# A change to a kernel

A Trainium2 kernel in Tile. Each change is traced through the code before it is run; then its result is given, and at the end why.

## The inputs

From the reference program:

~~~python
D_MODEL = 1024
BATCH = 1
SEQ = 2048
DEPTH = 1
D_MIX = D_MODEL
D_SSM = D_MIX // 2
D_CONV = D_MIX - D_SSM
SSM_GROUP = 16
N_SSM_GROUPS = D_SSM // SSM_GROUP
SSM_STATE = 64
CONV_HEAD_DIM = 64
N_CONV_HEADS = D_CONV // CONV_HEAD_DIM
CONV_WIDTH = 3
D_IN_PROJ = D_SSM + 3 * D_CONV
D_FF = 4 * D_MODEL
RMS_EPS = 1e-6
DT_MIN = 1e-3
DT_MAX = 1e-1
kernel_name = "hymba_s5_shortconv_sandwich_block"
_first_inputs = setup_inputs
_narrow_inputs = setup_inputs
~~~

The reference program's inputs, by name, type and shape:

~~~text
x: float32 [1, 2048, 1024]
g_pre_mix: float32 [1, 1024]
w_in: float32 [1, 1024, 2048]
lam_re: float32 [1, 32, 64]
lam_im: float32 [1, 32, 64]
log_dt: float32 [1, 32]
b_re: float32 [1, 32, 64, 16]
b_im: float32 [1, 32, 64, 16]
c_re: float32 [1, 32, 16, 64]
c_im: float32 [1, 32, 16, 64]
d_skip: float32 [1, 32, 16]
w_glu: float32 [1, 512, 512]
conv_w: float32 [1, 3, 512]
g_ssm_out: float32 [1, 512]
g_conv_out: float32 [1, 512]
w_out: float32 [1, 1024, 1024]
g_post_mix: float32 [1, 1024]
g_pre_mlp: float32 [1, 1024]
w_up: float32 [1, 1024, 4096]
w_down: float32 [1, 4096, 1024]
g_post_mlp: float32 [1, 1024]
~~~

## The kernel

This version passes the check below. Parts that the changes do not touch are left out, as marked.

~~~python
import math
from contextlib import ExitStack
import concourse.bass as bass
import concourse.tile as tile
from concourse import mybir
from concourse._compat import with_exitstack
from concourse.masks import make_identity
F32 = mybir.dt.float32
F32R = mybir.dt.float32r
BF16 = mybir.dt.bfloat16
I32 = mybir.dt.int32
AF = mybir.ActivationFunctionType
ALU = mybir.AluOpType
PSUM = bass.MemoryType.PSUM
DRAM = bass.MemoryType.DRAM
P = 128
LINE = 16
D = 1024
L = 2048
DM = 512
NG = 32
NS = 64
GH = 16
DFF = 4096
EPS = 1e-6
TC = 8
NCH = L // TC
BLK = 512
HALF = 1024
CB = BLK // TC
MAGIC = 1.5 * 2.0**23
# ... lines 32 to 34 left out
EXP_C = [1.0 / math.factorial(k) for k in range(1, 8)]
SIN_C = [(-1.0) ** k / math.factorial(2 * k + 1) for k in range(1, 7)]
COS_C = [(-1.0) ** k / math.factorial(2 * k) for k in range(1, 8)]
# ... lines 38 to 41 left out
TWO_PI_BELOW = 6.283185
GELU_A = 1.0 / 0.044715
GELU_S = 2.0 * math.sqrt(2.0 / math.pi) * 0.044715
# ... lines 45 to 74 left out
):
    nc = tc.nc
    V, A, G, T = nc.vector, nc.scalar, nc.gpsimd, nc.tensor
    def mm3(ps, lhs, rhs, start, stop):
        (lh, ll), (rh, rl) = lhs, rhs
        T.matmul(ps, lh, rh, start=start, stop=False)
        T.matmul(ps, lh, rl, start=False, stop=False)
        T.matmul(ps, ll, rh, start=False, stop=stop)
    ctx.enter_context(tc.manual_schedule(engines={mybir.EngineType.PE, mybir.EngineType.Pool}))
    const = ctx.enter_context(tc.tile_pool(name="const", bufs=1))
    dram = ctx.enter_context(tc.tile_pool(name="dram", bufs=1, space=DRAM))
    ident = const.tile([P, P], F32, name="ident")
    make_identity(nc, ident)
    ones = const.tile([P, P], F32, name="ones")
    G.memset(ones, 1.0)
    nhalf = const.tile([P, 8], F32, name="nhalf")
    G.memset(nhalf, -0.5)
    gpm = const.tile([P, 8], F32, name="gpm")
    nc.scalar.dma_start(out=gpm, in_=g_pre_mix)
    warm = const.tile([P, 1], F32, name="warm")
    A.activation(warm, nhalf[:, 0:1], AF.Square)
    rho = const.tile([P, 16], F32, name="rho")
    ztail = const.tile([P, 4, 2], F32, name="ztail")
    G.memset(ztail, 0.0)
    u_d = [dram.tile([8, P, NCH], F32, name=f"u_d{q}") for q in range(4)]
    y_d = [dram.tile([8, P, NCH], F32, name=f"y_d{q}") for q in range(4)]
    yc_d = [dram.tile([P, L], F32, name=f"yc_d{i}") for i in range(4)]
    x1_d = [dram.tile([P, D], F32, name=f"x1_d{t}") for t in range(16)]
    hn_d = [[dram.tile([P, 4, 512], F32, name=f"hn_d{h}{t}") for t in range(4)] for h in range(2)]
    hs_d = [{j: dram.tile([P, 4, 512], F32, name=f"hs_d{h}{j}") for j in (1, 3, 4, 6, 7)} for h in range(2)]
    hid_d = [{j: [dram.tile([P, 512], F32, name=f"hid_d{h}{j}{q}") for q in range(16)] for j in range(1, 8)}
             for h in range(2)]
    def rstd(dst, src, n, inv, tmp):
        G.tensor_scalar(tmp[:, :n], src, inv, EPS, op0=ALU.mult, op1=ALU.add)
        G.tensor_tensor(dst, tmp[:, :n], nhalf[:, :n], op=ALU.pow)
    pa = ExitStack()
    pl = ExitStack()
    prm = pl.enter_context(tc.tile_pool(name="prm", bufs=1, reuse_waits="tile"))
    ssm = pl.enter_context(tc.tile_pool(name="ssm", bufs=1, reuse_waits="tile"))
    act = pa.enter_context(tc.tile_pool(name="act", bufs=1, side="right", reuse_waits="tile"))
    psA = pa.enter_context(tc.tile_pool(name="psA", bufs=1, space=PSUM))
    def ps_tile(tag, shape=(P, BLK)):
        return psA.tile(list(shape), F32, name=tag, bufs={"mm": 4, "S": 1, "Y": 1, "pr": 2}[tag])
    def wrk():
        return act.tile([P, BLK], F32, name="wrk", bufs=6)
    def raw_tile():
        return act.tile([P, BLK], F32, name="raw", bufs=6)
    xt_v = xt.rearrange("(k p) t -> p k t", p=P)
    xb = {}
    rb = act.tile([P, 4, BLK], F32, name="rb", bufs=1)
    sqa = {}
    def load_x_k(blk, k, sums):
        raw = raw_tile()
        nc.sync.dma_start(out=raw, in_=xt_v[:, k, blk * BLK:(blk + 1) * BLK])
        h = act.tile([P, BLK], F32R, name="xh", bufs=16)
        l = act.tile([P, BLK], F32R, name="xl", bufs=16)
        A.activation(h, raw, AF.Copy, scale=gpm[:, k:k + 1])
        V.scalar_tensor_tensor(l, raw, gpm[:, k:k + 1], h.bitcast(F32), op0=ALU.mult, op1=ALU.subtract)
        xb.setdefault(blk, {})[k] = (h, l)
        if sums:
            sum_x_k(blk, k, raw)
        return raw
    def sum_x_k(blk, k, raw):
        if k == 0:
            sqa[blk] = wrk()
            A.activation(sqa[blk], raw, AF.Square)
        else:
            s = wrk()
            A.activation(s, raw, AF.Square)
            (G if blk == 0 else V).tensor_tensor(sqa[blk], sqa[blk], s, op=ALU.add)
    def split(dst_h, dst_l, raw, eng):
        A.activation(dst_h, raw, AF.Copy)
        eng.tensor_tensor(dst_l, raw, dst_h.bitcast(F32), op=ALU.subtract)
    def load_w(src, eng):
        raw = raw_tile()
        nc.sync.dma_start(out=raw, in_=src)
        h = act.tile([P, DM], F32R, name="wh", bufs=8)
        l = act.tile([P, DM], F32R, name="wl", bufs=8)
        split(h, l, raw, eng)
        return h, l
    def load_cv(ct):
        a, b = (load_w(w_cv[ct][:, j, :], V) for j in range(2))
        return [(w[0][:, P * k:P * k + P], w[1][:, P * k:P * k + P]) for w in (a, b) for k in range(4)]
    def proj(ps, w, blk):
        for k in range(8):
            mm3(ps, w[k], xb[blk][k], k == 0, k == 7)
    pss = {}
    def rho_ss(blk):
        p = ps_tile("pr", (P, 4))
        for t in range(4):
            T.matmul(p[:, t:t + 1], sqa[blk][:, t * P:(t + 1) * P], ones[:, 0:1], start=True, stop=True)
        tmp = act.tile([P, 4], F32, name="rtmp", bufs=3)
        V.tensor_scalar(tmp, p, 1.0 / D, EPS, op0=ALU.mult, op1=ALU.add)
        G.tensor_tensor(rho[:, 4 * blk:4 * blk + 4], tmp, nhalf[:, :4], op=ALU.pow)
        rho_dg(blk)
    dgs = {}
    def rho_dg(blk):
        dgs[blk] = []
        for t in range(4):
            dg = act.tile([P, P], F32, name="dg", bufs=4)
            G.tensor_scalar(dg, ident, rho[:, 4 * blk + t:4 * blk + t + 1], 1.0, op0=ALU.mult, op1=ALU.mult)
            dgs[blk].append(dg)
    def rho_bc(blk):
        p = ps_tile("pr")
        for t in range(4):
            T.matmul(p[:, t * P:(t + 1) * P], ones, dgs[blk][t], start=True, stop=True)
        A.activation(rb[:, blk, :], p, AF.Copy)
    def u_out(q, blk, ps):
        ut = wrk().rearrange("p (s c) -> p s c", s=8)
        V.tensor_tensor(ut, ps.rearrange("p (c s) -> p s c", s=8),
                        rb[:, blk, :].rearrange("p (c s) -> p s c", s=8), op=ALU.mult)
        nc.sync.dma_start(out=u_d[q][:, :, blk * CB:(blk + 1) * CB].rearrange("s p c -> p s c"), in_=ut)
    def big():
        return ssm.tile([P, 2, NCH], F32, name="big", bufs=7)
    NP = 48
    def t16(name):
        return prm.tile([P, NP], F32, name=name, tag="pv", bufs=18)
    def tmp16():
        return prm.tile([P, NP], F32, name="ptmp", bufs=8)
    def vexp(dst, src, scale=1.0):
        xs = tmp16()
        V.tensor_scalar(xs, src, scale, 88.7, op0=ALU.mult, op1=ALU.min)
        V.tensor_scalar(xs, xs, -88.0, None, op0=ALU.max)
        k = tmp16()
        V.tensor_scalar(k, xs, 1.0 / math.log(2.0), MAGIC, op0=ALU.mult, op1=ALU.add)
        V.tensor_scalar(k, k, MAGIC, 127.0, op0=ALU.subtract, op1=ALU.min)
# ... lines 201 to 203 left out
        q = tmp16()
        V.tensor_scalar(q, r, EXP_C[6], None, op0=ALU.mult)
        for i in range(5, -1, -1):
            V.scalar_tensor_tensor(q, q, EXP_C[i], r, op0=ALU.add, op1=ALU.mult)
        ki = prm.tile([P, NP], I32, name="ki", bufs=1)
        V.tensor_scalar(ki, k, 127.0, float(2**23), op0=ALU.add, op1=ALU.mult)
        V.scalar_tensor_tensor(dst, q, 1.0, ki.bitcast(F32), op0=ALU.add, op1=ALU.mult)
    pm = {}
    def ssm_params():
        ld = lambda ap, n: cl(ap, n)
        def cl(ap, name, shape=(P, NP)):
            t = prm.tile(list(shape), F32, name=name)
            nc.sync.dma_start(out=t, in_=ap)
            return t
# ... lines 218 to 231 left out
        V.tensor_tensor(lrdt, lr, dt, op=ALU.mult)
        w = t16("w")
        V.tensor_tensor(w, li, dt, op=ALU.mult)
        mag = t16("mag")
        vexp(mag, lrdt)
        r8 = prm.tile([P, NP], F32, name="r8")
        vexp(r8, lrdt, 8.0)
        wh = t16("whi")
        V.tensor_scalar(wh.bitcast(I32), w.bitcast(I32), -4096, None, op0=ALU.bitwise_and)
        wl = t16("wlo")
        V.tensor_tensor(wl, w, wh, op=ALU.subtract)
        t1 = t16("t1")
        V.tensor_scalar(t1, wh, INV_C1, None, op0=ALU.mult)
        n1 = tmp16()
        V.tensor_scalar(n1, t1, MAGIC, MAGIC, op0=ALU.add, op1=ALU.subtract)
        f1 = t16("f1")
        V.tensor_tensor(f1, t1, n1, op=ALU.subtract)
        e = t16("e")
        V.tensor_scalar(e, w, INV_C3, None, op0=ALU.mult)
        V.scalar_tensor_tensor(e, wl, INV_C2, e, op0=ALU.mult, op1=ALU.add)
        V.scalar_tensor_tensor(e, wh, INV_C2, e, op0=ALU.mult, op1=ALU.add)
        V.scalar_tensor_tensor(e, wl, INV_C1, e, op0=ALU.mult, op1=ALU.add)
        al = t16("al")
        n2 = tmp16()
        V.tensor_tensor(al, f1, e, op=ALU.add)
        V.tensor_scalar(n2, al, MAGIC, MAGIC, op0=ALU.add, op1=ALU.subtract)
        V.tensor_tensor(f1, f1, n2, op=ALU.subtract)
        V.tensor_tensor(al, f1, e, op=ALU.add)
        h = t16("h")
        V.tensor_scalar(h, al, math.pi, None, op0=ALU.mult)
        z = t16("z")
        V.tensor_tensor(z, h, h, op=ALU.mult)
        sp = tmp16()
        V.tensor_scalar(sp, z, SIN_C[5], None, op0=ALU.mult)
        for i in range(4, -1, -1):
            V.scalar_tensor_tensor(sp, sp, SIN_C[i], z, op0=ALU.add, op1=ALU.mult)
        sh = t16("sh")
        V.scalar_tensor_tensor(sh, sp, 1.0, h, op0=ALU.add, op1=ALU.mult)
        cp = tmp16()
        V.tensor_scalar(cp, z, COS_C[6], None, op0=ALU.mult)
        for i in range(5, -1, -1):
            V.scalar_tensor_tensor(cp, cp, COS_C[i], z, op0=ALU.add, op1=ALU.mult)
        sn = t16("sn")
        V.scalar_tensor_tensor(sn, cp, 1.0, sh, op0=ALU.add, op1=ALU.mult)
        V.tensor_scalar(sn, sn, 2.0, None, op0=ALU.mult)
        cs = t16("cs")
        V.tensor_tensor(cs, sh, sh, op=ALU.mult)
        V.tensor_scalar(cs, cs, -2.0, 1.0, op0=ALU.mult, op1=ALU.add)
        pr = prm.tile([P, NP, 9], F32, name="powr")
        pi = prm.tile([P, NP, 9], F32, name="powi")
# ... lines 282 to 285 left out
        for m in (1, 2, 4):
# ... lines 287 to 290 left out
            ta = ssm.tile([P, NP, 4], F32, name="ta", tag="big", bufs=7)
            tb = ssm.tile([P, NP, 4], F32, name="tb", tag="big", bufs=7)
# ... lines 293 to 295 left out
            ta = ssm.tile([P, NP, 4], F32, name="ta", tag="big", bufs=7)
            tb = ssm.tile([P, NP, 4], F32, name="tb", tag="big", bufs=7)
# ... lines 298 to 302 left out
        V.tensor_tensor(den, lr, lr, op=ALU.mult)
        V.tensor_tensor(d2, li, li, op=ALU.mult)
        V.tensor_tensor(den, den, d2, op=ALU.add)
        V.reciprocal(den, den)
        nr = t16("nr")
        V.tensor_scalar(nr, pr[:, :, 1], 1.0, None, op0=ALU.subtract)
        ni = pi[:, :, 1]
        cr_ = t16("coefr")
# ... lines 311 to 313 left out
        V.tensor_tensor(ta_, nr, lr, op=ALU.mult)
        V.tensor_tensor(tb_, ni, li, op=ALU.mult)
        V.tensor_tensor(ta_, ta_, tb_, op=ALU.add)
        V.tensor_tensor(cr_, ta_, den, op=ALU.mult)
        tc_ = tmp16()
        td_ = tmp16()
        V.tensor_tensor(tc_, ni, lr, op=ALU.mult)
        V.tensor_tensor(td_, nr, li, op=ALU.mult)
        V.tensor_tensor(tc_, tc_, td_, op=ALU.subtract)
        V.tensor_tensor(ci_, tc_, den, op=ALU.mult)
        yield
        Bbr = prm.tile([P, 16, GH], F32, name="bbr")
        Bbi = prm.tile([P, 16, GH], F32, name="bbi")
        Bs = prm.tile([P, NG, GH], F32, name="bs")
        crb = cr_[:, :16].unsqueeze(2).to_broadcast([P, 16, GH])
        cib = ci_[:, :16].unsqueeze(2).to_broadcast([P, 16, GH])
        tA = ssm.tile([P, NG, GH], F32, name="tA", tag="big", bufs=7)
        tB = ssm.tile([P, NG, GH], F32, name="tB", tag="big", bufs=7)
        a16, b16 = tA[:, :16], tB[:, :16]
        G.tensor_tensor(a16, Br, crb, op=ALU.mult)
        G.tensor_tensor(b16, Bi, cib, op=ALU.mult)
        G.tensor_tensor(Bbr, a16, b16, op=ALU.subtract)
        G.tensor_tensor(a16, Bi, crb, op=ALU.mult)
        G.tensor_tensor(b16, Br, cib, op=ALU.mult)
        G.tensor_tensor(Bbi, a16, b16, op=ALU.add)
# ... lines 339 to 342 left out
        wr = prm.tile([P, 16, 8], F32, name="pwr")
        wi = prm.tile([P, 16, 8], F32, name="pwi")
# ... lines 345 to 347 left out
        pn = prm.tile([P, NG, 9], F32, name="pown")
# ... lines 349 to 353 left out
        n8 = tmp16()
        V.tensor_scalar(f8, f1, 8.0, None, op0=ALU.mult)
        V.tensor_scalar(n8, f8, MAGIC, MAGIC, op0=ALU.add, op1=ALU.subtract)
        V.tensor_tensor(f8, f8, n8, op=ALU.subtract)
        V.tensor_scalar(q1, f8, MAGIC14, MAGIC14, op0=ALU.add, op1=ALU.subtract)
        V.tensor_tensor(q2, f8, q1, op=ALU.subtract)
        V.scalar_tensor_tensor(q2, e, 8.0, q2, op0=ALU.mult, op1=ALU.add)
        io = prm.tile([P, 32], F32, name="iota")
# ... lines 362 to 366 left out
        ang = ssm.tile([P, 16, 32], F32, name="ang", tag="big", bufs=7)
        ang2 = ssm.tile([P, 16, 32], F32, name="ang2", tag="big", bufs=7)
        ang3 = ssm.tile([P, 16, 32], F32, name="ang3", tag="big", bufs=7)
        V.tensor_tensor(ang, iob, q1[:, :16].unsqueeze(2).to_broadcast([P, 16, 32]), op=ALU.mult)
        V.tensor_tensor(ang2, iob, q2[:, :16].unsqueeze(2).to_broadcast([P, 16, 32]), op=ALU.mult)
        V.tensor_tensor(ang3, ang, ang2, op=ALU.add)
        V.tensor_scalar(ang3, ang3, MAGIC, MAGIC, op0=ALU.add, op1=ALU.subtract)
        V.tensor_tensor(ang, ang, ang3, op=ALU.subtract)
        V.tensor_tensor(ang, ang, ang2, op=ALU.add)
        V.tensor_scalar(ang, ang, 0.5, -0.5, op0=ALU.min, op1=ALU.max)
        rs_ = prm.tile([P, 16, 32], F32, name="rots")
        rc_ = prm.tile([P, 16, 32], F32, name="rotc")
        A.activation(rs_, ang, AF.Sin, scale=TWO_PI_BELOW)
        A.activation(ang2, ang, AF.Abs)
        hpi = prm.tile([P, LINE], F32, name="hpi")[:, :1]
        G.memset(hpi, math.pi / 2)
        A.activation(rc_, ang2, AF.Sin, scale=-TWO_PI_BELOW, bias=hpi)
        toep = []
        for i in range(2):
            t = prm.tile([P, 4, P], F32, name=f"toep{i}")
            G.memset(t, 0.0)
            toep.append(t)
        pm.update(r8=r8, Bbr=Bbr, Bbi=Bbi, Bs=Bs, C1=C1, C2=C2, dsk=dsk, wr=wr, wi=wi, pi=pi,
                  pn=pn, rs=rs_, rc=rc_, toep=toep)
    def cmul(eng, dst_r, dst_i, ar, ai, br, bi, shape, tag):
        def tmp():
            return ssm.tile(list(shape), F32, name=tag, bufs=2)
        a, b = tmp(), tmp()
        eng.tensor_tensor(a, ar, br, op=ALU.mult)
        eng.tensor_tensor(b, ai, bi, op=ALU.mult)
        eng.tensor_tensor(dst_r, a, b, op=ALU.subtract)
        a, b = tmp(), tmp()
        eng.tensor_tensor(a, ar, bi, op=ALU.mult)
        eng.tensor_tensor(b, ai, br, op=ALU.mult)
        eng.tensor_tensor(dst_i, a, b, op=ALU.add)
    Wt, Ft, Ut, Tp, Xs, rot = {}, {}, {}, {}, {}, {}
    Gt = {}
    def prep_v(j):
        sh = [P, 8, GH]
        g = [ssm.tile(sh, F32, name=f"G{i}", bufs=2) for i in range(2)]
# ... lines 407 to 413 left out
        f = ssm.tile(sh, F32, name="F", bufs=4)
        fa = ssm.tile(sh, F32, name="ftmp", bufs=1)
        pw = lambda t, o: t[:, o + 2 * j:o + 2 * j + 2, :].unsqueeze(3).to_broadcast(sh)
        cc = lambda t: t[:, 2 * j:2 * j + 2, :].unsqueeze(2).to_broadcast(sh)
        G.tensor_tensor(fa, pw(pm["pn"], 0), cc(pm["C1"]), op=ALU.mult)
        G.tensor_tensor(f, pw(pm["pi"], 16), cc(pm["C2"]), op=ALU.mult)
        G.tensor_tensor(f, fa, f, op=ALU.subtract)
        Ft[j] = f
    def prep_pe(p):
        pt = ps_tile("pr", (P, 4, P))
        W = ssm.tile([P, 4, P], F32, name="W", bufs=2)
# ... lines 425 to 443 left out
    def load_u(p):
        U = ssm.tile([P, 4, NCH], F32, name="U", bufs=2)
        q, g0 = p // 2, 4 * (p % 2)
        uv = u_d[q].rearrange("s (g h) c -> g s h c", h=GH)
        for g in range(4):
            nc.sync.dma_start(out=U[:, g, :], in_=uv[g0 + g])
        Ut[p] = U
    def rotation(j):
        sh = [P, 16, 16]
        t = [ssm.tile(sh, F32, name=f"rot{i}", bufs=2) for i in range(2)]
        lo = lambda n: pm[n][:, j, 0:16].unsqueeze(1).to_broadcast(sh)
        hi = lambda n: pm[n][:, j, 16:32].unsqueeze(2).to_broadcast(sh)
        cmul(G, t[0], t[1], hi("rc"), hi("rs"), lo("rc"), lo("rs"), sh, "rtmp_")
        rot[j] = t
    def ssm_s(j):
        U, W = Ut[j // 2], Wt[j]
        S = ps_tile("S", (P, 2, NCH))
# ... lines 461 to 466 left out
        V.tensor_tensor(tC, S, cs, op=ALU.mult)
        V.tensor_tensor(tS, S, sn, op=ALU.mult)
# ... lines 469 to 476 left out
        V.tensor_tensor(tC, zs, cs, op=ALU.mult)
        V.tensor_tensor(tS, zs, sn, op=ALU.mult)
        X = big()
# ... lines 480 to 484 left out
    def ssm_y(j):
        U, toep, X = Ut[j // 2], Tp[j // 2], Xs[j]
        Y = ps_tile("Y", (P, 2, NCH))
# ... lines 488 to 492 left out
        s = big()
        A.activation(s, Y, AF.Square)
        V.scalar_tensor_tensor(s, s, GELU_A, Y, op0=ALU.add, op1=ALU.mult)
        A.activation(s, s, AF.Sigmoid, scale=GELU_S)
        V.tensor_tensor(s, Y, s, op=ALU.mult)
# ... lines 498 to 502 left out
    for k in range(8):
        raw = load_x_k(2, k, False)
        wu.append(load_w(w_u[k * P:(k + 1) * P, :], V if k % 2 else G))
        sum_x_k(2, k, raw)
    def u_block(blk, kmajor, tags, hooks=()):
        pss = [ps_tile(t) for t in tags]
        wq = lambda k, q: tuple(w[:, q * P:(q + 1) * P] for w in wu[k])
        if kmajor:
            for k in range(8):
# ... lines 512 to 515 left out
            for q in range(4):
                u_out(q, blk, pss[q])
        else:
            for q in range(4):
                for k in range(8):
                    mm3(pss[q], wq(k, q), xb[blk][k], k == 0, k == 7)
                hooks[q]()
                for z in (range(2) if q == 1 else (q,) if q > 1 else ()):
                    u_out(z, blk, pss[z])
    mm4 = ["mm"] * 4
# ... lines 526 to 533 left out
    def u3(q):
        for k in range(8):
            mm3(ps3[q], tuple(w[:, q * P:(q + 1) * P] for w in wu[k]), xb[3][k], k == 0, k == 7)
# ... lines 537 to 552 left out
    cw = const.tile([P, LINE], F32, name="cw")[:, :12].rearrange("p (a b) -> p a b", b=4)
# ... lines 554 to 556 left out
    rho_ss(0)
    u_block(0, False, mm4, [lambda: None, lambda: rho_bc(0), lambda: None, lambda: rho_ss(1)])
    next(params, None)
    prep_v(0)
    prep_v(1)
    cvw = {}
    chunk = {}
    def load_chunk(n):
        i = n % 4
        for g, t in enumerate((i, 8 + i, 4 + i)):
            cvw[n, g] = load_cv(t)
    u_block(1, True, mm4, [lambda: None] * 2 + [lambda: rho_bc(1)])
    load_chunk(0)
    prep_pe(0)
# ... lines 571 to 578 left out
    def pool(name, key, **kw):
        sb[key] = pb.enter_context(tc.tile_pool(name=name, bufs=1, reuse_waits="tile", **kw))
    def mid(name, key, **kw):
        sb[key] = pm_.enter_context(tc.tile_pool(name=name, bufs=1, reuse_waits="tile", **kw))
    def open_left():
        pool("xl", "XL")
        pool("sbw", "W")
        mid("sbl", "L")
    def open_right():
        pool("xr", "XR", side="right")
        mid("sbr", "R", side="right")
    def c8(dt=F32R):
        return sb["XL"].tile([P, 4, 512], dt, name="c8", bufs=4)
    def b8(dt=F32R):
        return sb["XR"].tile([P, 4, 512], dt, name="b8", bufs=14)
    def w2a(dt=F32R):
        return sb["W"].tile([P, 512], dt, name="w2a", bufs=8)
    def s2k():
        return sb["L"].tile([P, 512], F32, name="s2k", bufs=9)
    def r4(name):
        return sb["R"].tile([P, D], F32, name=name, bufs=2)
    def small(name, n, bufs=2):
        return sb["R"].tile([P, LINE], F32, name=name, bufs=bufs)[:, :n]
    def split2(h, l, src, eng):
        raw = s2k()
        nc.sync.dma_start(out=raw, in_=src)
        split(h, l, raw, eng)
    yr, yhl, mh, mc, sqs = {}, {}, {}, {}, {}
    def yprep(blk):
        if blk == 1:
            a, b = c8(), c8()
            hl = [(a[:, q, :], b[:, q, :]) for q in range(4)]
            rs = [t[:, 512 * j:512 * j + 512] for t in (r4("o"), r4("o")) for j in range(2)]
        else:
            hl = [(w2a(), w2a()) for q in range(4)]
            rs = [s2k() for _ in range(4)]
        for q in range(4):
            r = rs[q].rearrange("p (s c) -> p s c", s=8)
            nc.sync.dma_start(out=r, in_=y_d[q][:, :, blk * CB:(blk + 1) * CB].rearrange("s p c -> p s c"))
            nat = lambda t: t.rearrange("p (c s) -> p s c", s=8)
            h, l = hl[q]
            A.activation(nat(h), r, AF.Copy)
            V.tensor_tensor(nat(l), r, nat(h.bitcast(F32)), op=ALU.subtract)
            yr[blk, q] = r
        yhl[blk] = hl
    events = {}
    for j in range(16):
        g = 1 + round(2.6 * j)
        events.setdefault(g, []).append(("S", j))
        events.setdefault(g + 3, []).insert(0, ("Y", j))
        if j % 2 == 0 and j:
            events.setdefault(max(0, g - 4), []).append(("U", j // 2))
            events.setdefault(g - 2, []).append(("P", j // 2))
    def hook(g):
        for kind, j in events.get(g, ()):
            if kind == "U":
                load_u(j)
            elif kind == "P":
                prep_pe(j)
            elif kind == "S":
                ssm_s(j)
                if j + 2 < 16:
                    rotation(j + 2)
                    if j % 2 == 0 and j + 4 < 16:
                        pass
            else:
                ssm_y(j)
                if j + 4 < 16:
                    prep_v(j + 4)
    g = 0
    for n in range(8):
        hf, i = divmod(n, 4)
        for b in range(2):
            blk = 2 * hf + b
            if g == 45:
                pl.close()
                open_left()
                yprep(0)
                gluh, glul = c8(), c8()
                for k in range(4):
                    split2(gluh[:, k, :], glul[:, k, :], w_glu[k * P:(k + 1) * P, :], V)
            r2 = act.tile([P, BLK], F32, name="r2", bufs=2)
            A.activation(r2, rb[:, blk, :], AF.Square)
            ps = ps_tile("mm")
            proj(ps, cvw[n, 0], blk)
            hp = wrk()
            V.tensor_tensor(hp, ps, r2, op=ALU.mult)
            hook(g)
            ps = ps_tile("mm")
            proj(ps, cvw[n, 1], blk)
            zz = act.tile([P, BLK + 2], F32, name="zz", bufs=2)
            G.tensor_copy(zz[:, 0:2], ztail[:, i, :])
            V.tensor_tensor(zz[:, 2:], ps, hp, op=ALU.mult)
            G.tensor_copy(ztail[:, i, :], zz[:, BLK:BLK + 2])
            c = wrk()
            A.activation(c, zz[:, 2:], AF.Copy, scale=cw[:, 2, i:i + 1])
            V.scalar_tensor_tensor(c, zz[:, 1:BLK + 1], cw[:, 1, i:i + 1], c, op0=ALU.mult, op1=ALU.add)
            V.scalar_tensor_tensor(c, zz[:, 0:BLK], cw[:, 0, i:i + 1], c, op0=ALU.mult, op1=ALU.add)
            hook(g + 1)
            ps = ps_tile("mm")
            proj(ps, cvw[n, 2], blk)
            yt = wrk()
            V.tensor_tensor(yt, ps, c, op=ALU.mult)
            nc.sync.dma_start(out=yc_d[i][:, blk * BLK:(blk + 1) * BLK], in_=yt)
            hook(g + 2)
            g += 3
            if b == 0 and n + 1 < 8:
                load_chunk(n + 1)
            if n == 3:
                for k in range(8):
                    load_x_k(2 + b, k, False)
    pa.close()
    open_right()
    psB = pb.enter_context(tc.tile_pool(name="psB", bufs=1, space=PSUM))
    def pst(tag, shape=(P, BLK)):
        return psB.tile(list(shape), F32, name=tag, bufs={"A": 4, "B": 3, "C": 1}[tag])
    gcv = small("gcv", 4, 1)
    nc.sync.dma_start(out=gcv, in_=g_conv)
    def sumsq(blk, br, i, src):
        t = s2k()
        if br:
            A.activation(t, src, AF.Square)
        else:
            G.tensor_tensor(t, src, src, op=ALU.mult)
        if i == 0:
            sqs[blk, br] = t
        else:
            (V if br else G).tensor_tensor(sqs[blk, br], sqs[blk, br], t, op=ALU.add)
    def cprep(blk):
        h, l = (c8(), c8()) if blk % 2 else (b8(), b8())
        mc[blk] = (h, l)
        for i in range(4):
            yc = s2k()
            nc.sync.dma_start(out=yc, in_=yc_d[i][:, blk * BLK:(blk + 1) * BLK])
            A.activation(h[:, i, :], yc, AF.Copy, scale=gcv[:, i:i + 1])
            V.scalar_tensor_tensor(l[:, i, :], yc, gcv[:, i:i + 1], h[:, i, :].bitcast(F32),
                                   op0=ALU.mult, op1=ALU.subtract)
            sumsq(blk, 1, i, yc)
    def glu(blk):
        h, l = b8(), b8()
        mh[blk] = (h, l)
        for m in range(4):
            ps = pst("B")
            for k in range(4):
                mm3(ps, (gluh[:, k, m * P:(m + 1) * P], glul[:, k, m * P:(m + 1) * P]),
                    yhl[blk][k], k == 0, k == 3)
            sg = s2k()
            A.activation(sg, ps, AF.Sigmoid)
            V.tensor_tensor(sg.rearrange("p (c s) -> p c s", s=8),
                            yr[blk, m].rearrange("p s c -> p c s"),
                            sg.rearrange("p (c s) -> p c s", s=8), op=ALU.mult)
            A.activation(h[:, m, :], sg, AF.Copy, scale=gss[:, m:m + 1])
            V.scalar_tensor_tensor(l[:, m, :], sg, gss[:, m:m + 1], h[:, m, :].bitcast(F32),
                                   op0=ALU.mult, op1=ALU.subtract)
            sumsq(blk, 0, m, sg)
            for _ in range(2):
                next(wo_steps, None)
    wo = {}
    def load_wo():
        for h in (1, 0):
            for k in range(4 * h, 4 * h + 4):
                wo[k] = b8()
            for dh in range(2):
                for k in range(4 * h, 4 * h + 4):
                    t = wo[k]
                    split2(t[:, 2 * dh, :], t[:, 2 * dh + 1, :],
                           w_out[k * P:(k + 1) * P, dh * 512:dh * 512 + 512], V if h else G)
                    yield
    rrs = {}
    def norms(blk, br):
        pq = pst("C", (P, 4))
        for t in range(4):
            T.matmul(pq[:, t:t + 1], sqs[blk, br][:, t * P:(t + 1) * P], ones[:, 0:1], start=True, stop=True)
        rr = small(f"rr{br}", 4)
        sr = small("sr", 4)
        rh = rho[:, 4 * blk:4 * blk + 4]
        if br:
            V.tensor_tensor(sr, pq, rh, op=ALU.mult)
            V.tensor_tensor(sr, sr, rh, op=ALU.mult)
            V.tensor_scalar(sr, sr, 1.0 / DM, EPS, op0=ALU.mult, op1=ALU.add)
        else:
            V.tensor_scalar(sr, pq, 1.0 / DM, EPS, op0=ALU.mult, op1=ALU.add)
        G.tensor_tensor(rr, sr, nhalf[:, :4], op=ALU.pow)
        if br:
            V.tensor_tensor(rr, rr, rh, op=ALU.mult)
        rrs[blk, br] = rr
    def junk():
        return sb["R"].tile([P, D], BF16, name="junk", bufs=1)
    def wout(blk, aside=()):
        aside = iter(aside)
        for t in range(4):
            tt = 4 * blk + t
            xx = r4("xx")
            nc.sync.dma_start(out=xx, in_=x[tt * P:(tt + 1) * P, :])
            o = r4("o")
            for br, m in ((1, mc[blk]), (0, mh[blk])):
                for dh in range(2):
                    sl = slice(dh * 512, dh * 512 + 512)
                    ps = pst("A")
                    for k in range(4):
                        w = wo[4 * br + k]
                        mm3(ps, tuple(z[:, k, t * P:(t + 1) * P] for z in m),
                            (w[:, 2 * dh, :], w[:, 2 * dh + 1, :]), k == 0, k == 3)
                    if t == 0 and dh == 0:
                        norms(blk, br)
                    rr = rrs[blk, br]
                    if br:
                        A.activation(o[:, sl], ps, AF.Copy, scale=rr[:, t:t + 1])
                    else:
                        V.scalar_tensor_tensor(o[:, sl], ps, rr[:, t:t + 1], o[:, sl],
                                               op0=ALU.mult, op1=ALU.add)
                    next(aside, None)
            s1 = small("s1", 4)
            A.activation(junk(), o, AF.Square, accum_out=s1[:, 0:1])
            V.tensor_tensor(o, o, gpo, op=ALU.mult)
            rstd(s1[:, 1:2], s1[:, 0:1], 1, 1.0 / D, s1[:, 2:3])
            V.scalar_tensor_tensor(xx, o, s1[:, 1:2], xx, op0=ALU.mult, op1=ALU.add)
            nc.sync.dma_start(out=x1_d[tt], in_=xx)
            s3 = small("s3", 4)
            A.activation(junk(), xx, AF.Square, accum_out=s3[:, 0:1])
            V.tensor_tensor(o, xx, gmb, op=ALU.mult)
            rstd(s3[:, 1:2], s3[:, 0:1], 1, 1.0 / D, s3[:, 2:3])
            V.tensor_scalar(o, o, s3[:, 1:2], None, op0=ALU.mult)
            dst = hn_d[blk // 2][t].rearrange("p (k b) c -> p k b c", b=2)[:, :, blk % 2, :]
            nc.sync.dma_start(out=dst, in_=o.rearrange("p (k c) -> p k c", k=2))
    ORDER = (1, 4, 5, 7, 3, 2, 6)
    LEFT = {1: ((0, 0), 1, (1, 1)), 2: ((1, 0), 1, (1, 1)), 3: ((0, 0),), 4: ((1, 1),), 5: ((0, 0), 1, (0, 1)),
            6: ((1, 0), -1, (0, 0)), 7: ((0, 1), -1, (1, 1))}
    RIGHT = {1: ((0, 0), 1, (1, 1)), 2: ((0, 0),), 3: ((0, 1), -1, (1, 1)), 4: ((1, 0), -1, (0, 0)), 5: ((1, 1),),
             6: ((0, 0), 1, (0, 1)), 7: ((1, 0), 1, (1, 1))}
    pm_op = {1: ALU.add, -1: ALU.subtract}
    def hsum(hf, t, get):
        u, v = get(), get()
        nc.sync.dma_start(out=u, in_=hn_d[hf][t])
        for i, j in enumerate((1, 3, 4, 6, 7)):
            (k0, b0), sign, (k1, b1) = RIGHT[j]
            dst = v[:, i, :] if i < 4 else u[:, 2 * k0 + b0, :]
            V.tensor_tensor(dst, u[:, 2 * k0 + b0, :], u[:, 2 * k1 + b1, :], op=pm_op[sign])
            nc.sync.dma_start(out=hs_d[hf][j][:, t, :], in_=dst)
    X, rows = {}, {}
    def xload(hf, j):
        rows[hf, j] = r = b8(F32)
        if j in hs_d[hf]:
            nc.sync.dma_start(out=r, in_=hs_d[hf][j])
        else:
            ((k, b),) = RIGHT[j]
            for t in range(4):
                nc.sync.dma_start(out=r[:, t, :], in_=hn_d[hf][t][:, 2 * k + b, :])
    def xbuild(hf, j):
        r = rows.pop((hf, j))
        get = c8 if j in ORDER[:4:2] else b8
        h, l = get(), get()
        X[hf, j] = h, l
        for k in range(4):
            pt = pst("B" if k % 4 else "C")
            for t in range(4):
                T.transpose(pt[:, t * P:(t + 1) * P], r[:, t, k * P:(k + 1) * P], ident)
            A.activation(h[:, k, :], pt, AF.Copy)
            V.tensor_tensor(l[:, k, :], pt, h[:, k, :].bitcast(F32), op=ALU.subtract)
            yield
    gss = sb["R"].tile([P, LINE], F32, name="gss", bufs=1)[:, :4]
    nc.sync.dma_start(out=gss, in_=g_ssm)
    yprep(1)
    cprep(0)
    gpo = sb["R"].tile([P, D], F32, name="gp", bufs=1)
    nc.sync.dma_start(out=gpo, in_=g_post_mix.partition_broadcast(P))
    gmb = sb["R"].tile([P, D], F32, name="gm", bufs=1)
    nc.sync.dma_start(out=gmb, in_=g_pre_mlp.partition_broadcast(P))
    wo_steps = load_wo()
    glu(0)
    glu(1)
    for _ in wo_steps:
        pass
    yprep(2)
    NF = DFF // 256
    wraw, W = {}, {}
    def wload(n):
        f = n % NF
        wraw[n] = r = b8(F32)
        for i in range(2):
            nc.sync.dma_start(out=r[:, 2 * i:2 * i + 2, :], in_=w_up[2 * f + i])
    def wprep(n, j, eng=G, tmp=None):
        r = wraw[n]
        q = [r[:, 2 * i + k, :] for i, k in LEFT[j][::2]]
        src = q[0]
        if len(q) > 1:
            src = (tmp or t2)()
            eng.tensor_tensor(src, q[0], q[1], op=pm_op[LEFT[j][1]])
        h, l = (w2a(), w2a()) if j in ORDER[:4] else (w2b(), w2b())
        split(h, l, src, V)
        W[n, j] = h, l
    def first():
        wload(0)
        xload(0, ORDER[0])
        for j in ORDER[:2]:
            for _ in xbuild(0, j):
                yield
            xload(0, ORDER[ORDER.index(j) + 1])
            for i in ORDER[2 * (j == ORDER[1]):][:2]:
                wprep(0, i, V, s2k)
                yield
    wout(0, (cprep(1) for _ in range(1)))
    glu(2)
    yprep(3)
    wout(1, (cprep(2) for _ in range(1)))
    glu(3)
    wout(2, (hsum(0, i // 4 - 1, lambda: c8(F32)) if i % 4 == 3 and i > 3 else None for i in range(16)))
    hsum(0, 3, lambda: c8(F32))
    cprep(3)
    wout(3, first())
    pm_.close()
    mid("sbu", "U")
    def w2b(dt=F32R):
        return sb["U"].tile([P, 512], dt, name="w2b", bufs=8)
    def t2(shape=(P, 512), dt=F32):
        return sb["U"].tile(list(shape), dt, name="t2", bufs=14)
    def square(c):
        A.activation(c, c, AF.Relu)
        A.activation(c, c, AF.Square)
    def product(hf, n, j, st):
        ps = pst("A")
        (wh, wl), (xh, xl) = W.pop((n, j)), X[hf, j]
        for k in range(4):
            sl = slice(k * P, k * P + P)
            mm3(ps, (wh[:, sl], wl[:, sl]), (xh[:, k, :], xl[:, k, :]), k == 0, k == 3)
        if j in (1, 4, 5):
            st["e", j] = e = t2()
        if j == 1:
            A.activation(e, ps, AF.Copy)
        elif j == 4:
            st[0, 0] = c = t2()
            V.tensor_tensor(c, ps, st["e", 1], op=ALU.add)
            A.activation(e, ps, AF.Copy)
        elif j == 5:
            c = st[0, 0]
            V.tensor_tensor(c, c, ps, op=ALU.subtract)
# ... lines 915 to 924 left out
        elif j == 2:
# ... lines 926 to 928 left out
            square(c)
        else:
            c = st[1, 1]
            V.tensor_tensor(c, ps, c, op=ALU.add)
            square(c)
    def hidden(hf, f, st):
        for j in ORDER:
            q = [st[i, b] for b, i in LEFT[j][::2]]
            src = q[0]
            if len(q) > 1:
                src = t2()
                V.tensor_tensor(src, q[0], q[1], op=pm_op[LEFT[j][1]])
            nc.sync.dma_start(out=hid_d[hf][j][f], in_=src)
    wd = w_down.rearrange("(f i p) d -> f i p d", i=2, p=P)
    DORDER = (1, 3, 4, 5, 7, 2, 6)
    todo = [(j, s) for j in DORDER for s in range(8)]
    opnd = {}
    def dload(j, s):
        sides = []
        for side in range(3):
            if side < 2:
                raws = [[(w2b if side else w2a)(F32)] for _ in range(2)]
                for q in range(2):
                    nc.sync.dma_start(out=raws[q][0], in_=hid_d[side][j][2 * s + q])
            else:
                raws = [[t2() for _ in RIGHT[j][::2]] for _ in range(2)]
                for q in range(2):
                    for r, (i, dh) in zip(raws[q], RIGHT[j][::2]):
                        nc.sync.dma_start(out=r, in_=wd[2 * s + q][i][:, dh * 512:dh * 512 + 512])
            sides.append(raws)
        out_ = []
        for side, raws in enumerate(sides):
            t = b8() if side else c8()
            for q, r in enumerate(raws):
                if len(r) > 1:
                    G.tensor_tensor(r[0], r[0], r[1], op=pm_op[RIGHT[j][1]])
                split(t[:, q, :], t[:, 2 + q, :], r[0], V)
            out_.append(t)
        opnd[j, s] = out_
    xload(0, ORDER[3])
    for j in ORDER[4:]:
        wprep(0, j, V)
    builds = [(0, j) for j in ORDER[2:]]
    for hf in range(2):
        for f in range(NF):
            n = hf * NF + f
            last = hf == 0 and f == NF - 1
            if n + 1 < 2 * NF:
                wload(n + 1)
            if last:
                builds = [(1, j) for j in ORDER]
                xload(*builds[0])
                xload(*builds[1])
            st = {}
            for at, j in enumerate(ORDER):
                product(hf, n, j, st)
                if builds and (at or not last):
                    for _ in xbuild(*builds.pop(0)):
                        pass
                    if len(builds) > 1:
                        xload(*builds[1])
                if n + 1 < 2 * NF:
                    wprep(n + 1, j)
                elif at in (4, 5):
                    dload(*todo[at - 4])
            hidden(hf, f, st)
            if n in (2, 4, 6, 8):
                hsum(1, n // 2 - 1, lambda: b8(F32))
    gpl = [t2() for _ in range(2)]
    for c in range(2):
        nc.sync.dma_start(out=gpl[c], in_=g_post_mlp[c * 512:c * 512 + 512].partition_broadcast(P))
    acc8 = [b8(F32) for _ in range(8)]
    def acc(hf, b, t):
        a = acc8[4 * hf + 2 * b + t // 2].rearrange("p a c -> p (a c)")
        return a[:, D * (t % 2):D * (t % 2) + D]
    def add_out(j, hf, t, ps):
        q = lambda b, dh: acc(hf, b, t)[:, dh * 512:dh * 512 + 512]
        put = lambda b, dh: A.activation(q(b, dh), ps, AF.Copy)
        add = lambda b, dh: V.tensor_tensor(q(b, dh), ps, q(b, dh), op=ALU.add)
        sub = lambda b, dh: V.tensor_tensor(q(b, dh), q(b, dh), ps, op=ALU.subtract)
        if j == 1:
            put(0, 0)
            V.tensor_copy(q(1, 1), ps)
        elif j == 3:
            put(0, 1)
            add(1, 1)
        elif j == 4:
            add(0, 0)
            put(1, 0)
        elif j == 5:
            sub(0, 0)
            add(0, 1)
        elif j == 7:
            add(0, 0)
        elif j == 2:
            add(1, 0)
            sub(1, 1)
        else:
            add(1, 1)
    def junk2():
        return t2((P, D), BF16)
    def f4():
        return sb["U"].tile([P, 8], F32, name="f4", bufs=20)
    def x1row(tt):
        xx = [t2() for _ in range(2)]
        for c in range(2):
            nc.sync.dma_start(out=xx[c], in_=x1_d[tt][:, c * 512:c * 512 + 512])
        return xx
    COL = [slice(0, 512), slice(512, 1024)]
    def whole(hf, t):
        tt, a = 8 * hf + t, acc(hf, 0, t)
        xx, s1 = x1row(tt), f4()
        A.activation(junk2(), a, AF.Square, accum_out=s1[:, 0:1])
        rstd(s1[:, 1:2], s1[:, 0:1], 1, 1.0 / D, s1[:, 2:3])
        for c, sl in enumerate(COL):
            V.scalar_tensor_tensor(a[:, sl], a[:, sl], s1[:, 1:2], gpl[c], op0=ALU.mult, op1=ALU.mult)
            V.tensor_tensor(xx[c], xx[c], a[:, sl], op=ALU.add)
            nc.sync.dma_start(out=out[tt * P:(tt + 1) * P, sl], in_=xx[c])
    fin = {}
    def first_half(hf, t):
        a, s1 = acc(hf, 1, t), f4()
        fin[hf, t] = s1
        A.activation(junk2()[:, :512], a[:, :512], AF.Square, accum_out=s1[:, 0:1])
        V.tensor_scalar(s1[:, 0:1], s1[:, 0:1], 1.0 / D, EPS, op0=ALU.mult, op1=ALU.add)
        V.tensor_tensor(a[:, :512], a[:, :512], gpl[0], op=ALU.mult)
    def last_half(hf, t):
        tt, a, s1 = 8 * hf + 4 + t, acc(hf, 1, t), fin[hf, t]
        xx = x1row(tt)
        A.activation(junk2()[:, :512], a[:, 512:], AF.Square, accum_out=s1[:, 1:2])
        V.tensor_tensor(a[:, 512:], a[:, 512:], gpl[1], op=ALU.mult)
        V.tensor_scalar(s1[:, 2:3], s1[:, 1:2], 1.0 / D, s1[:, 0:1], op0=ALU.mult, op1=ALU.add)
        G.tensor_tensor(s1[:, 3:4], s1[:, 2:3], nhalf[:, :1], op=ALU.pow)
        for c, sl in enumerate(COL):
            V.scalar_tensor_tensor(xx[c], a[:, sl], s1[:, 3:4], xx[c], op0=ALU.mult, op1=ALU.add)
            nc.sync.dma_start(out=out[tt * P:(tt + 1) * P, sl], in_=xx[c])
    BANKS = ["A"] * 4 + ["B"] * 3 + ["C"]
    later = []
    for at, (j, s) in enumerate(todo):
        if at + 2 < len(todo):
            dload(*todo[at + 2])
        if s == 0:
            ps = [pst(tag) for tag in BANKS]
        def mms(hf, t, s_, q):
            a, b = opnd[j, s_][hf], opnd[j, s_][2]
            sl = slice(t * P, t * P + P)
            mm3(ps[4 * hf + t], (a[:, q, sl], a[:, 2 + q, sl]), (b[:, q, :], b[:, 2 + q, :]),
                s_ == 0 and q == 0, s_ == 7 and q == 1)
        final = j == DORDER[-1]
        if final and s == 6:
            continue
        if final and s == 7:
            for hf in range(2):
                for t in range(4):
# ... lines 1082 to 1085 left out
                    last_half(hf, t)
            continue
        for hf in range(2):
            for q in range(2):
                for t in range(4):
                    mms(hf, t, s, q)
                    if s == 7 and q == 1:
                        add_out(j, hf, t, ps[4 * hf + t])
                        if j == 7:
                            later.append((whole, hf, t))
                        elif j == 2:
                            later.append((first_half, hf, t))
            if later and s != 7:
                fn, *args = later.pop(0)
                fn(*args)
    pm_.close()
    pb.close()
_ORDER = ["x", "xt", "w_u", "w_cv", "w_glu", "w_out", "w_up", "w_down", "lam_re", "lam_im", "log_dt", "b_re", "b_im",
          "b_ri", "b_ir", "c_ri", "c_ir", "d_skip", "g_pre_mix", "g_ssm", "g_conv", "conv_w", "g_post_mix", "g_pre_mlp",
          "g_post_mlp"]
def _layout(inputs):
    import numpy as np
    v = {k: np.asarray(a)[0] for k, a in inputs.items()}
    ap = lambda a: a.reshape(16, 2, NS, *a.shape[2:]).transpose(1, 2, 0, *range(3, a.ndim + 1)).reshape(P, 16, *a.shape[2:])
    two = lambda a, b: np.concatenate([a, b], 0)
    par = lambda a: np.concatenate([ap(a), two(a.T, a.T)], 1)
    col = lambda a, n: a.reshape(n, P).T
    coltile = lambda w: w.reshape(8, P, -1, P).transpose(2, 1, 0, 3)
    o = {
        "x": v["x"],
# ... lines 1116 to 1123 left out
        "lam_im": par(v["lam_im"]),
        "log_dt": par(np.broadcast_to(v["log_dt"][:, None], (NG, NS))),
        "b_re": ap(v["b_re"]),
        "b_im": ap(v["b_im"]),
# ... lines 1128 to 1141 left out
def kernel(**inputs):
    import concourse.bacc as _bacc
    from concourse.bass_utils import run_bass_kernel_spmd as _run
    nc = _bacc.Bacc("TRN2", target_bir_lowering=False, num_devices=1)
    laid = _layout(inputs)
    arrays, args = {}, []
    for name in _ORDER:
        a = laid[name]
        arrays[f"in_{name}_dram"] = a
        args.append(nc.dram_tensor(f"in_{name}_dram", a.shape, mybir.dt.from_np(a.dtype), kind="ExternalInput").ap())
    args.append(nc.dram_tensor("out_dram", (L, D), F32, kind="ExternalOutput").ap())
# ... lines 1153 to 1157 left out
~~~

## The check

Each version is built for the chip and then run in the instruction-level simulator with its race detector on. The run must end, and the outputs must be finite and agree with the reference within bounds. A version can fail by a data race, a semaphore race, a deadlock, NaN or inf, wrong values, a read of memory that it has not written, or a refusal by the build. The simulator fills memory that was never written with NaN and refuses most reads of bytes that still belong to an earlier tile. Tile gives a tile its slot at its first write; tiles of one tag take their slots in the order in which the code first writes them, while other ready work may be reordered; a deadlock over slots is found when the kernel is built.

## Change 1, to the kernel above

~~~diff
--- before.py
+++ after.py
@@ -1,5 +1,6 @@
 import math
 from contextlib import ExitStack
+from itertools import chain
 import concourse.bass as bass
 import concourse.tile as tile
 from concourse import mybir
@@ -603,6 +604,9 @@
         raw = s2k()
         nc.sync.dma_start(out=raw, in_=src)
         split(h, l, raw, eng)
+    def run(*gens):
+        for _ in chain(*gens):
+            pass
     yr, yhl, mh, mc, sqs = {}, {}, {}, {}, {}
     def yprep(blk):
         if blk == 1:
@@ -613,14 +617,16 @@
             hl = [(w2a(), w2a()) for q in range(4)]
             rs = [s2k() for _ in range(4)]
         for q in range(4):
-            r = rs[q].rearrange("p (s c) -> p s c", s=8)
+            yr[blk, q] = r = rs[q].rearrange("p (s c) -> p s c", s=8)
             nc.sync.dma_start(out=r, in_=y_d[q][:, :, blk * CB:(blk + 1) * CB].rearrange("s p c -> p s c"))
+        yhl[blk] = hl
+        yield
+        for q in range(4):
             nat = lambda t: t.rearrange("p (c s) -> p s c", s=8)
-            h, l = hl[q]
+            (h, l), r = hl[q], yr[blk, q]
             A.activation(nat(h), r, AF.Copy)
             V.tensor_tensor(nat(l), r, nat(h.bitcast(F32)), op=ALU.subtract)
-            yr[blk, q] = r
-        yhl[blk] = hl
+            yield
     events = {}
     for j in range(16):
         g = 1 + round(2.6 * j)
@@ -653,7 +659,7 @@
             if g == 45:
                 pl.close()
                 open_left()
-                yprep(0)
+                run(yprep(0))
                 gluh, glul = c8(), c8()
                 for k in range(4):
                     split2(gluh[:, k, :], glul[:, k, :], w_glu[k * P:(k + 1) * P, :], V)
@@ -694,12 +700,11 @@
         return psB.tile(list(shape), F32, name=tag, bufs={"A": 4, "B": 3, "C": 1}[tag])
     gcv = small("gcv", 4, 1)
     nc.sync.dma_start(out=gcv, in_=g_conv)
-    def sumsq(blk, br, i, src):
-        t = s2k()
+    def sumsq(blk, br, i, t):
         if br:
-            A.activation(t, src, AF.Square)
+            A.activation(t, t, AF.Square)
         else:
-            G.tensor_tensor(t, src, src, op=ALU.mult)
+            G.tensor_tensor(t, t, t, op=ALU.mult)
         if i == 0:
             sqs[blk, br] = t
         else:
@@ -707,13 +712,21 @@
     def cprep(blk):
         h, l = (c8(), c8()) if blk % 2 else (b8(), b8())
         mc[blk] = (h, l)
-        for i in range(4):
-            yc = s2k()
-            nc.sync.dma_start(out=yc, in_=yc_d[i][:, blk * BLK:(blk + 1) * BLK])
+        raw = {}
+        for i in range(-2, 4):
+            if i < 2:
+                raw[i + 2] = s2k()
+                nc.sync.dma_start(out=raw[i + 2], in_=yc_d[i + 2][:, blk * BLK:(blk + 1) * BLK])
+                if i < 0:
+                    continue
+            if i == 0:
+                yield
+            yc = raw[i]
             A.activation(h[:, i, :], yc, AF.Copy, scale=gcv[:, i:i + 1])
             V.scalar_tensor_tensor(l[:, i, :], yc, gcv[:, i:i + 1], h[:, i, :].bitcast(F32),
                                    op0=ALU.mult, op1=ALU.subtract)
             sumsq(blk, 1, i, yc)
+            yield
     def glu(blk):
         h, l = b8(), b8()
         mh[blk] = (h, l)
@@ -788,6 +801,8 @@
                         V.scalar_tensor_tensor(o[:, sl], ps, rr[:, t:t + 1], o[:, sl],
                                                op0=ALU.mult, op1=ALU.add)
                     next(aside, None)
+            if t == 3:
+                run(aside)
             s1 = small("s1", 4)
             A.activation(junk(), o, AF.Square, accum_out=s1[:, 0:1])
             V.tensor_tensor(o, o, gpo, op=ALU.mult)
@@ -810,6 +825,7 @@
     def hsum(hf, t, get):
         u, v = get(), get()
         nc.sync.dma_start(out=u, in_=hn_d[hf][t])
+        yield
         for i, j in enumerate((1, 3, 4, 6, 7)):
             (k0, b0), sign, (k1, b1) = RIGHT[j]
             dst = v[:, i, :] if i < 4 else u[:, 2 * k0 + b0, :]
@@ -838,8 +854,7 @@
             yield
     gss = sb["R"].tile([P, LINE], F32, name="gss", bufs=1)[:, :4]
     nc.sync.dma_start(out=gss, in_=g_ssm)
-    yprep(1)
-    cprep(0)
+    run(yprep(1), cprep(0))
     gpo = sb["R"].tile([P, D], F32, name="gp", bufs=1)
     nc.sync.dma_start(out=gpo, in_=g_post_mix.partition_broadcast(P))
     gmb = sb["R"].tile([P, D], F32, name="gm", bufs=1)
@@ -847,9 +862,7 @@
     wo_steps = load_wo()
     glu(0)
     glu(1)
-    for _ in wo_steps:
-        pass
-    yprep(2)
+    run(wo_steps)
     NF = DFF // 256
     wraw, W = {}, {}
     def wload(n):
@@ -869,22 +882,20 @@
         W[n, j] = h, l
     def first():
         wload(0)
-        xload(0, ORDER[0])
         for j in ORDER[:2]:
-            for _ in xbuild(0, j):
+            xload(0, j)
+        yield
+        for i, j in enumerate(ORDER[:2]):
+            for n in ORDER[2 * i:2 * i + 2]:
                 yield
-            xload(0, ORDER[ORDER.index(j) + 1])
-            for i in ORDER[2 * (j == ORDER[1]):][:2]:
-                wprep(0, i, V, s2k)
-                yield
-    wout(0, (cprep(1) for _ in range(1)))
+                wprep(0, n, V, s2k)
+            yield from xbuild(0, j)
+        xload(0, ORDER[2])
+    wout(0, chain(yprep(2), cprep(1)))
     glu(2)
-    yprep(3)
-    wout(1, (cprep(2) for _ in range(1)))
+    wout(1, chain(yprep(3), cprep(2)))
     glu(3)
-    wout(2, (hsum(0, i // 4 - 1, lambda: c8(F32)) if i % 4 == 3 and i > 3 else None for i in range(16)))
-    hsum(0, 3, lambda: c8(F32))
-    cprep(3)
+    wout(2, chain(cprep(3), *(hsum(0, t, lambda: c8(F32)) for t in range(4))))
     wout(3, first())
     pm_.close()
     mid("sbu", "U")
@@ -993,7 +1004,7 @@
                     dload(*todo[at - 4])
             hidden(hf, f, st)
             if n in (2, 4, 6, 8):
-                hsum(1, n // 2 - 1, lambda: b8(F32))
+                run(hsum(1, n // 2 - 1, lambda: b8(F32)))
     gpl = [t2() for _ in range(2)]
     for c in range(2):
         nc.sync.dma_start(out=gpl[c], in_=g_post_mlp[c * 512:c * 512 + 512].partition_broadcast(P))
~~~

### Trace

1. Hunks in order.
   - Import of `chain`.
   - New `run(*gens)` drains generators one after another.
   - `yprep` becomes a generator: four DMAs, `yhl` set, a yield, then four conversions with a yield each (tags `w2a`, `s2k`, or `c8` and `o` for block 1).
   - `run(yprep(0))` at g == 45.
   - `sumsq` squares in place instead of into a new `s2k` tile.
   - `cprep` becomes a generator that loads two tiles ahead (`s2k`; `b8` or `c8`).
   - `wout` drains `aside` at t == 3.
   - `hsum` gains a yield after its load.
   - `run(yprep(1), cprep(0))`.
   - `run(wo_steps)`, and `yprep(2)` moves into `wout(0)`.
   - `first` loads two `rows` tiles at once and reorders `wprep` and `xbuild`.
   - New chains for `wout(0..2)`; `run(hsum(1, ...))`.

2. Is a generator created and never run? `yprep` is called for 0 and 1 under `run`, and for 2 and 3 in chains. `cprep` is called for 0 under `run`, and for 1, 2 and 3 in chains. `hsum` with hf 0 is in the chain of `wout(2)`, and with hf 1 under `run`. `aside = iter(aside)` makes the tuple default safe for `next(aside, None)`. Before the drain a `wout` makes 4 x 2 x 2 = 16 calls of `next(aside, None)`, and whatever remains is drained at t == 3. Nothing is left unrun.

3. `yprep` keys: `yr[blk, q] = r = ...` is set in the first loop, and `(h, l), r = hl[q], yr[blk, q]` reads it in the second. `glu` reads `yhl[blk][k]` and `yr[blk, m]`. For block 2, `wout(0)` has ended before `glu(2)`; for block 3, `wout(1)` has ended before `glu(3)`. The DMA into `r` still precedes `A.activation(nat(h), r, AF.Copy)` in trace order, so Tile records the dependency.

4. In-place `sumsq`. Does it overwrite a value still needed? In `cprep` the readers of `yc` are the A copy and the V `scalar_tensor_tensor`, both traced before `sumsq(blk, 1, i, yc)`. In `glu` the readers of `sg` are also an A copy and a V `scalar_tensor_tensor` ahead of it. The Pool product `G.tensor_tensor(t, t, t, op=ALU.mult)` touches SBUF only, and each partition depends on itself, so no Q7 core reads another core's bytes. Output and input coincide exactly, element for element. At i == 0 the tile becomes `sqs`; `raw[0]` is not read again. The write-after-read pairs across engines are traced accesses that Tile orders.

5. `cprep` loop by hand.
   - i = -2 loads `raw[0]`; i = -1 loads `raw[1]`.
   - i = 0 loads `raw[2]`, yields, then converts 0 and yields.
   - i = 1 loads `raw[3]`, converts 1.
   - i = 2 and 3 convert only.
   The DMA index is i + 2, from 0 to 3, matching `yc_d`. All four are converted and the generator yields five times.

6. `s2k` has 9 slots. Does `wout(0)` overrun them?
   - Before it: `sqs[0,1]`, `sqs[0,0]`, `sqs[1,1]` not yet made, `sqs[1,0]`. That is 3.
   - The first `next` follows `norms(0, 1)` and takes 4 for `yprep(2)`: at most 7.
   - Calls 2 to 5 convert. By call 3 `norms(0, 0)` is traced, so both block-0 sums can go: `sqs[1,0]` plus 4 is 5.
   - Call 6 loads `raw[0..2]`: 8. Call 7 converts 0, which stays as `sqs[1,1]`. Call 8 loads `raw[3]`: 9, then frees `raw[1]`.
   The peak is 9 of 9. `wout(1)` has the same figures with `sqs[2,0]` in place of `sqs[1,0]`.

7. `s2k` elsewhere. At `cprep(0)` there are 4 held by `yprep(0)` plus up to 4 raws: 8. In `glu(0)` there are 4, `sqs[0,1]`, `sqs[0,0]`, a current `sg` and a `split2` raw: 8. In `glu(2)` there are `yr` 4, `sqs[1,0]`, `sqs[1,1]`, `sqs[2,0]` and a further `sg`: 8. `wout(2)` has `sqs[2,0]`, `sqs[3,0]` and raws. None needs a tile whose release comes later in the code.

8. `w2a`, 8 slots: `yprep(2)` needs 8, and `glu(0)`, their last reader for block 0, is earlier. `yprep(3)` comes after `glu(2)`. The four `wprep` calls in `first` take 8 after `glu(3)`. For block 1, `o` lends both slots; `glu(1)` reads them before `wout(0)` writes its first `o`.

9. `c8`, 4 slots. `gluh`, `glul` and the block-1 pair fill it. `cprep(1)` in `wout(0)` takes the pair that `glu(1)` freed. `cprep(3)` in `wout(2)` takes two; `mc[1]` went with `wout(1)` and the glu pair with `glu(3)`. Does `hsum` now starve, since `mc[3]` holds two for all of `wout(3)`? `hsum(0, 0)` takes the other two. Resuming it traces its adds and stores before `hsum(0, 1)` calls `get()`, so the next pair waits only for earlier work. `hsum(0, 3)` ends at call 10. `xbuild(0, 1)` then takes its pair: 2 + 2 = 4. The pipelining is lost, but no cycle forms.

10. `b8`, 14 slots.
   - At `wout(0)`: wo 8, `mc[0]` 2, `mh[0]` 2, `mh[1]` 2: 14, and its chain takes only `w2a`, `s2k` and `c8`.
   - In `wout(1)`: wo 8, `mh[1]` 2, `mh[2]` 2, then `mc[2]` 2: 14.
   - `glu(3)`: wo 8, `mc[2]` 2, `mh[2]` 2, `mh[3]` 2: 14.
   - In `first`: wo 8, `mh[3]` 2, `wraw[0]`, two `rows`: 13. `xbuild(0, 1)` frees one: 12. `xbuild(0, 4)` adds its pair: 14.
   - Its transposes free `rows[0,4]`, and `xload(0, ORDER[2])` then brings 13 back to 14.
   The extra early load fits exactly.

11. `first` by hand: call 1 loads; call 2 only steps; call 3 `wprep(0, 1)`; call 4 `wprep(0, 4)` and the first k of `xbuild(0, 1)`; calls 5 to 7 the rest; call 8 steps; call 9 `wprep(0, 5)`; call 10 `wprep(0, 7)` and the first k of `xbuild(0, 4)`; calls 11 to 13 the rest; call 14 `xload(0, 5)`. The inner `n` is local to `first` and is passed as `j`. `(tmp or t2)` never reaches `t2`, because `s2k` is given. The main code then calls `xload(0, ORDER[3])` and `builds` starts at (0, 5), whose `rows` entry exists.

12. DRAM order. `hsum(0, t)` reads `hn_d[0][t]`, whose halves come from `wout(0)` and `wout(1)`, both complete. `xload(0, 1)` and `xload(0, 4)` read `hs_d[0]`, finished in `wout(2)`. `xload(0, 5)` reads `hn_d[0]`. The Trainium skill says that two DMAs on one queue are not ordered and need a completion wait; these are tracked DRAM tiles, traced writer first, for which Tile emits that wait.

13. PE keeps code order. The `xbuild` transposes use "C" for k = 0 at call 4, while `norms(3, 0)` used "C" before call 3, and its readers on V are traced. The "B" tiles of `glu(3)` were read earlier. Each wait in PE order points to earlier work: the `rows` DMA comes from `hs_d`, and that from `hsum`. Pool gains no instruction in the moved parts.

14. The left-out lines (among them parts of `product`) could shadow `chain` or `run` only by redefining them; no printed line does. The riskiest new accesses are the ninth `s2k` slot at `raw[3]` in `wout(0)`, closed by `norms(blk, br)` standing ahead of `next(aside, None)`, and the fourteenth `b8` slot in `xbuild(0, 4)`, closed by the earlier transposes that free `rows[0,1]`. No fault was found, so the forecast is that the version passes.

Verdict before the run: it passes the check (chance of passing: 88 in 100).

### Result

The version passed the check.

## Why change 1 passed

A near version deadlocked:

~~~text
DeadlockException: Deadlock detected!
Tile s2k_5160 (needed by I-5161, InstActivation from kernel.py::706) is waiting for a slot of tag 's2k' (without tag= or offset=, a tile's tag is its name) of pool 'sbl' (bufs=9); all of that tag's slots are held by s2k_4864, s2k_5002, s2k_5003, s2k_5004, s2k_5005, s2k_5120, s2k_5122, s2k_5140, s2k_5156.
Tile B_5403 (needed by I-5404, InstMatmult from kernel.py::81) is waiting for a slot of tag 'B' (without tag= or offset=, a tile's tag is its name) of pool 'psB' (bufs=3); all of that tag's slots are held by B_5341, B_5361, B_5382.
[cut]
~~~

From that version to this one:

~~~diff
--- before.py
+++ after.py
@@ -701,10 +701,9 @@
     gcv = small("gcv", 4, 1)
     nc.sync.dma_start(out=gcv, in_=g_conv)
-    def sumsq(blk, br, i, src):
-        t = s2k()
+    def sumsq(blk, br, i, t):
         if br:
-            A.activation(t, src, AF.Square)
+            A.activation(t, t, AF.Square)
         else:
-            G.tensor_tensor(t, src, src, op=ALU.mult)
+            G.tensor_tensor(t, t, t, op=ALU.mult)
         if i == 0:
             sqs[blk, br] = t
~~~

One place that fills its tag exactly is tag `s2k` (bufs=9) while `wout(0)` runs `chain(yprep(2), cprep(1))`. When `cprep(1)` loads `raw[3]`, the live tiles are `sqs[1,0]`, four `yr[2, q]` and four raws, of which `raw[0]` is already `sqs[1,1]`: 1 + 4 + 4 = 9. `A.activation(t, t, AF.Square)` squares in place, so no tenth tile is requested, and the V add that follows frees `raw[1]`.

The near version ran `t = s2k()` in `sumsq`. By instruction numbering, the holders are likely `s2k_4864` = `sqs[1,0]`, `s2k_5002` to `s2k_5005` = the `yr` tiles of block 2, `s2k_5120` = `raw[1]`, `s2k_5122` = `raw[2]`, `s2k_5140` = `sqs[1,1]` and `s2k_5156` = `raw[3]`. The refused tile `s2k_5160` is the square output for i = 1. Its own instruction, I-5161, is the last reader of `raw[1]`; the `yr` tiles wait for `glu(2)`, and `sqs[1,0]` and `sqs[1,1]` for `wout(1)`, later in the code; `raw[2]` and `raw[3]` wait for squares whose own output tiles come after `s2k_5160`. No holder can be released first. The wait on `B_5403` is likely a consequence in the matmuls of `glu(2)`.

The rule, slots given at first write in code order per tag, comes from the check's text; the full tag comes from the message. The build ends there, so nothing reaches a chip.

The trace in hindsight. The forecast was right, for the right reason. Step 6 decided it: 1 + 4 + 3 = 8 at call 6, and 9 at `raw[3]`, exactly bufs=9; step 4 showed that the in-place square loses no value still needed. The near version's nine holders agree with that count. The counts of 8 for `glu(0)` and `glu(2)` in step 7 are upper bounds, because in code order `yr[blk, 0]` has had its last reader before the second `sg` is requested. The pass settles, for the build and simulator, the doubts over the fourteenth `b8` slot in step 10 and the `c8` slots in step 9. "The pipelining is lost" in step 9 is a matter of speed that is not run. Step 14 assumed that the left-out lines do not redefine `chain` or `run`; the pass is consistent with that.

To carry over. When loads are prefetched deeper or woven into another stage, count every live tile of the tag at the deepest load, including long-lived sums and tiles held for a later stage. Then check whether the instruction that would free one itself requests a further tile of that tag.
